# A change to a kernel

A Trainium2 kernel in raw Bass. Each change is traced through the code before it is run; then its result is given, and at the end why.

## The inputs

From the reference program:

~~~python
D_MODEL = 1024
BATCH = 1
SEQ = 1024
DEPTH = 2
DEC_BATCH = 8
DEC_SEQ = 4
PAST_LEN = 2048
PAGE_SIZE = 128
N_EVEN = (DEPTH + 1) // 2
N_ODD = DEPTH // 2
CONV_CH = D_MODEL // 2
CONV_W = 3
DA_HEADS = 4
DA_DIM = D_MODEL // (4 * DA_HEADS)
DA_WIDTH = 2 * DA_HEADS * DA_DIM
IN0 = 3 * CONV_CH + 3 * DA_WIDTH
ML_HEADS = 4
ML_DIM = D_MODEL // ML_HEADS
ML_CHUNK = 64
IN1 = 4 * D_MODEL + 2 * ML_HEADS
D_FF = -(-8 * D_MODEL // (3 * 256)) * 256
Q_BLOCK = 128
EPS = 1e-6
kernel_name = "hybrid_conv_diffattn_mlstm_decode_step"
_drawn_inputs = setup_inputs
def setup_inputs(seed: int = 0) -> dict:
    key = jax.random.key(seed)
    ks = jax.random.split(key, 24)
    n_pages = PAST_LEN // PAGE_SIZE
    n_used = DEC_BATCH * n_pages
    n_phys = n_used + n_used // 4
    def nrm(k, shape, scale):
        return jax.random.normal(k, shape, jnp.float32) * scale
    return {
        'x_prompt': nrm(ks[0], (BATCH, SEQ, D_MODEL), 1.0),
        'x_sample': nrm(ks[1], (DEC_BATCH, DEC_SEQ, D_MODEL), 1.0),
        'cache_k': nrm(ks[2], (N_EVEN, n_phys, PAGE_SIZE, DA_HEADS, 2 * DA_DIM), 1.0),
        'cache_v': nrm(ks[3], (N_EVEN, n_phys, PAGE_SIZE, DA_HEADS, 2 * DA_DIM), 1.0),
        'state_conv': nrm(ks[4], (N_EVEN, DEC_BATCH, CONV_W - 1, CONV_CH), 1.0),
        'state_C': nrm(ks[5], (N_ODD, DEC_BATCH, ML_HEADS, ML_DIM, ML_DIM), ML_DIM ** -0.5),
        'state_n': nrm(ks[6], (N_ODD, DEC_BATCH, ML_HEADS, ML_DIM), 1.0),
        'state_m': nrm(ks[7], (N_ODD, DEC_BATCH, ML_HEADS), 1.0),
        'page_table': jax.random.permutation(ks[8], n_phys)[:n_used].reshape(DEC_BATCH, n_pages).astype(jnp.int32),
        'norms': 1.0 + nrm(ks[9], (DEPTH, 4, D_MODEL), 0.05),
        'w_in0': nrm(ks[10], (N_EVEN, D_MODEL, IN0), D_MODEL ** -0.5),
        'conv_w0': nrm(ks[11], (N_EVEN, CONV_W, CONV_CH), CONV_W ** -0.5),
        'lam0': nrm(ks[12], (N_EVEN, 4, DA_DIM), 0.1),
        'subln_g0': 1.0 + nrm(ks[13], (N_EVEN, 2 * DA_DIM), 0.05),
        'w_out0': nrm(ks[14], (N_EVEN, D_MODEL, D_MODEL), D_MODEL ** -0.5),
        'w_in1': nrm(ks[15], (N_ODD, D_MODEL, IN1), D_MODEL ** -0.5),
        'b_if1': jnp.concatenate([nrm(ks[16], (N_ODD, ML_HEADS), 0.1),
                                  3.0 + nrm(ks[17], (N_ODD, ML_HEADS), 0.1)], axis=-1),
        'mh_g1': 1.0 + nrm(ks[18], (N_ODD, D_MODEL), 0.05),
        'w_out1': nrm(ks[19], (N_ODD, D_MODEL, D_MODEL), D_MODEL ** -0.5),
        'w_gu': nrm(ks[20], (DEPTH, D_MODEL, 2 * D_FF), D_MODEL ** -0.5),
        'w_down': nrm(ks[21], (DEPTH, D_FF, D_MODEL), D_FF ** -0.5),
    }
def setup_inputs(seed=0):
    import zlib
    import numpy as np
    out = dict(_drawn_inputs(seed))
    spreads = {}
    factors = {}
    for name, (base, spread) in spreads.items():
        noise = np.random.default_rng([zlib.crc32(name.encode()), seed]).standard_normal(out[name].shape)
        drawn = base * np.exp(spread * noise) if base else spread * noise
        out[name] = jnp.asarray(drawn.astype(out[name].dtype))
    for name, factor in factors.items():
        out[name] = (out[name] * factor).astype(out[name].dtype)
    return out
~~~

## The kernel

This version passes the check below. Parts that the changes do not touch are left out, as marked.

~~~python
import math
from contextlib import ExitStack
import concourse.bass as bass
from concourse import mybir
F32 = mybir.dt.float32
F16 = mybir.dt.float16
I32 = mybir.dt.int32
ALU = mybir.AluOpType
ACT = mybir.ActivationFunctionType
AX = mybir.AxisListType
ds = bass.ds
P = 128
# ... lines 13 to 15 left out
NB, NS = 8, 4
TS = NB * NS
T = SEQ + TS
GW = T // 3
NTT = SEQ // P + 1
# ... lines 21 to 28 left out
EPS = 1e-6
LAM_INIT = 0.8 - 0.6 * math.exp(0.0)
BIG = 1e30
MLD = 256
# ... lines 33 to 51 left out
def build(nc, x_p, x_s, cache_k, cache_v, state_conv, state_C, state_n, state_m, page_table, norms, w_in0,
# ... lines 53 to 55 left out
    with ctx:
# ... lines 57 to 65 left out
        ident = sb("ident", [P, P])
# ... lines 67 to 75 left out
        roots = sb("roots", [P, 4, NTT])
        ps = ctx.enter_context(nc.psum_tensor("ps", [P, 8, 512], F32))
# ... lines 78 to 84 left out
        def group(bank):
            return ps[:, bank:bank + 3, 0:GW]
# ... lines 87 to 90 left out
        def by3(row):
            return row.rearrange("p (g t) -> p g t", g=3)
# ... lines 93 to 105 left out
        evac = [sem("evac0"), sem("evac1")]
# ... lines 107 to 141 left out
        def load_tile(sp, c, r, src, kt, n=P, wait=True):
# ... lines 143 to 146 left out
            sp.dma_start(w_raw[:, s, 0:kt * n].rearrange("p (k n) -> p k n", k=kt), src).then_inc(w_loaded[s], 16)
        def split_hi(act, c, r, kt, n=P, first=False):
# ... lines 149 to 152 left out
            act.activation(w_split[:, s, 0, 0:kt * n], w_raw[:, s, 0:kt * n], ACT.Copy, scale=WS).then_inc(w_hi, 1)
# ... lines 154 to 158 left out
        def products(pe, c, r, x, kt, m=P, n=P, col=0, bank=None, signal=True, made=None):
            s = c % 2
            pe.wait_ge(w_ready, c + 1 + 2 * r)
            pe.wait_ge(evac[s], c // 2 + r)
# ... lines 163 to 175 left out
        GATES, QKVO, WO1 = FF0 + 60, FF0 + 61, FF0 + 93
# ... lines 177 to 180 left out
        def out_of_banks(c, r):
            return c // 2 + 1 + r
# ... lines 183 to 186 left out
        def add_squares(pool, n):
            for k in range(KD):
# ... lines 189 to 192 left out
                else:
                    pool.wait_ge(ssq_added, KD * n + k)
                    pool.tensor_tensor(ssq, ssq, sq[k % 2], ALU.add).then_inc(ssq_added, 1)
        def square(act, n, k, r, src):
            act.wait_ge(ssq_added, KD * n + k - 1 + 2 * r)
            act.activation(sq[k % 2], src, ACT.Square).then_inc(sq_ready, 1)
# ... lines 199 to 211 left out
        def act_roots(act, q, n):
            act.wait_ge(root_in, q + 1)
            act.activation(roots[:, 1, 0:n], roots[:, 0, 0:n], ACT.Abs_reciprocal_sqrt).then_inc(root_out, 1)
# ... lines 215 to 250 left out
        def dve_after(dve, chain, n, layer, which):
# ... lines 252 to 254 left out
            for k in range(KD):
                chain.link(dve.tensor_tensor(tmp[k % 2], ybuf[:, k, :], rs, ALU.mult))
                dve.scalar_tensor_tensor(hT[:, k, :], tmp[k % 2], gains[:, col + k:col + k + 1], hT[:, k, :],
                                         ALU.mult, ALU.add).then_inc(h_ready, 1)
        def dve_last(dve, chain):
            dve_roots(dve, chain, norm_q(7), norm_d(7), diag_row, T, D * EPS)
            rs = flat(root_bank(7), T).rearrange("p (a t) -> p a t", a=1)
            for a, b in ((0, 3 * P), (3 * P, 6 * P), (6 * P, T)):
                y = ybuf[:, :, a:b]
                chain.link(dve.tensor_tensor(y, y, rs[:, :, a:b].to_broadcast([P, KD, b - a]), ALU.mult))
                for k in range(KD):
                    g = gains[:, GN(1, 3) + k:GN(1, 3) + k + 1]
                    dve.scalar_tensor_tensor(hT[:, k, a:b], ybuf[:, k, a:b], g, hT[:, k, a:b], ALU.mult,
                                             ALU.add).then_inc(h_ready, 1)
# ... lines 269 to 281 left out
        def act_before(act, n, h0, m):
# ... lines 283 to 286 left out
            for k in range(KD):
                act.wait_ge(t_ready, KD * m + k + 1)
                act.activation(u[:, 0, k, :], tmp[k % 4], ACT.Copy).then_inc(u_hi, 1)
# ... lines 290 to 304 left out
        def act_project(act, c0, stage, kt_next):
            def tile(i, j, last):
                split_hi(act, c0 + j + 1, i, kt_next if last else KD)
                act.wait_ge(mm_done, at(c0 + j, i))
# ... lines 309 to 311 left out
                act.activation(yt, group(3 * ((c0 + j) % 2)), ACT.Copy,
                               scale=1 / WS).then_inc(evac[(c0 + j) % 2], 1)
                act.wait_ge(evac[(c0 + j) % 2], out_of_banks(c0 + j, i))
                act.wait_ge(ssq_added, KD * stage + j - 1 + 2 * i)
                alone(act)
                act.activation(by3(sq[j]), yt, ACT.Square).then_inc(sq_ready, 1)
# ... lines 318 to 337 left out
        def act_ffn(act, c0, layer, stage, more):
            for half_ in range(2):
                c, n0 = c0 + 30 * half_, 22 * layer + 11 * half_
                a, b = c % 2, (c + 1) % 2
                def gate_up(i, j, last):
                    split_hi(act, c + j + 1, i, KF if last else KD)
                    if j == 0:
                        act.wait_ge(mm_done, at(c, i))
                        act.wait_ge(evac[b], (c + 1) // 2 + i)
                        act.activation(by3(gate), group(3 * a), ACT.Silu, scale=1 / WS).then_inc(evac[a], 1)
                    else:
                        act.wait_ge(evac[b], out_of_banks(c + 1, i))
                        alone(act)
                        act.activation(hid[:, 0, ds(i, 1), :], one(hidf), ACT.Copy).then_inc(hid_hi, 1)
                over_pairs(act, 22, gate_up)
                def down(i, j, last):
# ... lines 354 to 357 left out
                    if half_ == 0:
                        act.wait_ge(mm_done, at(e, i))
                        alone(act)
                        act.activation(yt, group(3 * (e % 2)), ACT.Copy, scale=1 / WS).then_inc(evac[e % 2], 1)
                    else:
                        act.wait_ge(evac[e % 2], out_of_banks(e, i))
                        act.wait_ge(ssq_added, KD * stage + j - 1 + 2 * i)
                        alone(act)
                        act.activation(by3(sq[j]), yt, ACT.Square).then_inc(sq_ready, 1)
                over_pairs(act, 8, down)
        def dve_ffn(dve, c0, layer, more):
            for half_ in range(2):
                c, n0 = c0 + 30 * half_, 22 * layer + 11 * half_
                a, b = c % 2, (c + 1) % 2
                def gate_up(i, j, last):
# ... lines 373 to 376 left out
                    dve.wait_ge(evac[a], out_of_banks(c, i))
                    dve.wait_ge(hid_hi, n0 + i)
                    dve.wait_ge(hid_ready, n0 + i)
                    dve.scalar_tensor_tensor(by3(hidf), group(3 * b), 1 / WS, by3(gate),
                                             ALU.mult, ALU.mult).then_inc(evac[b], 1)
                    dve.wait_ge(evac[b], out_of_banks(c + 1, i))
# ... lines 383 to 386 left out
                def down(i, j, last):
# ... lines 388 to 394 left out
                    dve.scalar_tensor_tensor(yt, group(3 * (e % 2)), 1 / WS, yt,
                                             ALU.mult, ALU.add).then_inc(evac[e % 2], 1)
# ... lines 397 to 468 left out
        def act_proj0(act, chain):
            def qk(i, j, last):
                split_hi(act, QK + j + 1, i, KD)
                if j == 0:
                    act.wait_ge(mm_done, at(QK, i))
                    alone(act)
                    act.activation(qT[:, ds(i, 1), :].rearrange("p a (g t) -> p (a g) t", g=3), group(0), ACT.Copy,
                                   scale=1 / WS).then_inc(evac[0], 1)
            over_pairs(act, 8, qk)
            def v(i, j, last):
                split_hi(act, V + j + 1, i, KD)
                if j == 0:
                    act.wait_ge(mm_done, at(V, i))
                    alone(act)
                    act.activation(vT[:, ds(2 * i, 1), :].rearrange("p a (g t) -> p (a g) t", g=3), group(0),
                                   ACT.Copy, scale=1 / WS).then_inc(evac[0], 1)
            over_pairs(act, 4, v)
            with act.Fori(0, 2) as i:
                for m in range(6):
                    c, r = CXB + m, 3 * i
                    split_hi(act, c + 1, r, KD)
                    if m % 3 == 0:
                        act.wait_ge(mm_done, at(c, r))
                        act.wait_ge(gate_c_used, 2 * i + m // 3)
                        act.activation(by3(gate_c), group(3 * (c % 2)), ACT.Copy,
                                       scale=1 / WS).then_inc(evac[c % 2], 1)
                    if m % 3 == 2:
                        act.wait_ge(evac[c % 2], out_of_banks(c, r))
                        alone(act)
                        act.activation(mix[:, 0, ds(2 * i + m // 3, 1), :], one(y_b), ACT.Copy).then_inc(yb_hi, 1)
        def dve_proj0(dve, chain):
            def qk(i, j, last):
                split_lo(dve, QK + j + 1, i, KD)
                if j:
                    dve.wait_ge(mm_done, at(QK + 1, i))
                    dve.tensor_scalar(kT[:, ds(i, 1), :].rearrange("p a (g t) -> p (a g) t", g=3), group(3), 1 / WS,
                                      None, ALU.mult).then_inc(evac[1], 1)
            over_pairs(dve, 8, qk)
            def v(i, j, last):
                split_lo(dve, V + j + 1, i, KD)
                if j:
                    dve.wait_ge(mm_done, at(V + 1, i))
                    dve.tensor_scalar(vT[:, ds(2 * i + 1, 1), :].rearrange("p a (g t) -> p (a g) t", g=3), group(3),
                                      1 / WS, None, ALU.mult).then_inc(evac[1], 1)
            over_pairs(dve, 4, v)
            per = 2 * 7
            with dve.Fori(0, 2) as i:
                chain.enter(i, per)
                for m in range(6):
# ... lines 518 to 521 left out
                    if m % 3 == 1:
# ... lines 523 to 525 left out
                        dve.wait_ge(evac[(c - 1) % 2], out_of_banks(c - 1, r))
# ... lines 527 to 532 left out
                        dve.scalar_tensor_tensor(
                            conv_s_in[:, :, 2:6], ps[:, b + 2, SEQ - 2 * GW:GW].rearrange("p (b t) -> p b t", b=NB),
                            1 / WS, gate_c[:, SEQ:T].rearrange("p (b t) -> p b t", b=NB),
                            ALU.mult, ALU.mult).then_inc(evac[c % 2], 1)
                        dve.wait_ge(evac[c % 2], out_of_banks(c, r))
# ... lines 538 to 542 left out
                        for k in range(3):
# ... lines 544 to 552 left out
                            else:
                                chain.mark(dve.scalar_tensor_tensor(yp, xp, w, yp, ALU.mult, ALU.add))
                                dve.scalar_tensor_tensor(ys, xs, w, ys, ALU.mult, ALU.add).then_inc(gate_c_used, 1)
                    if m % 3 == 2:
# ... lines 557 to 561 left out
                        dve.scalar_tensor_tensor(by3(y_b), group(b), 1 / WS, by3(conv_y), ALU.mult,
                                                 ALU.mult).then_inc(evac[c % 2], 1)
                        dve.wait_ge(evac[c % 2], out_of_banks(c, r))
# ... lines 565 to 568 left out
        def pe_heads(pe):
            with pe.Fori(0, HEADS) as h:
                def transposes(src, n):
                    for tt in range(NTT):
                        w = P if tt < NTT - 1 else TS
                        ins = pe.transpose(ps[0:w, 4 + tt // 4, (tt % 4) * P:(tt % 4 + 1) * P],
                                           src[:, tt * P:tt * P + w], ident[:, :])
# ... lines 576 to 608 left out
                for i in range(8):
# ... lines 610 to 614 left out
                    for j in range(i + 1):
                        ins = pe.transpose(flat(4, 1024)[:, j * P:(j + 1) * P], prob[2 * (i % 2)][:, j * P:(j + 1) * P],
                                           ident[:, :])
# ... lines 618 to 623 left out
        def act_heads(act):
            with act.Fori(0, HEADS) as h:
                act.wait_ge(vk_t, 2 * h + 1)
                act.activation(v_nat, flat(4, 1024), ACT.Copy)
                act.activation(kv_s_nat[:, 1, ds(h, 1), :], ps[0:TS, 6:7, 0:P], ACT.Copy).then_inc(v_ev, 1)
# ... lines 629 to 638 left out
                def out(i):
                    act.wait_ge(pv_done, 8 * h + i + 1)
                    act.activation(att[:, i * P:(i + 1) * P], ps[:, 6 + i % 2, 0:P], ACT.Copy).then_inc(pv_ev, 1)
                for i in range(8):
# ... lines 643 to 648 left out
                    act.activation(prob_t[i % 2][:, 0:(i + 1) * P], flat(4, 1024)[:, 0:(i + 1) * P],
                                   ACT.Copy).then_inc(pt_ev, 1)
# ... lines 651 to 658 left out
                act.activation(mix[:, 0, ds(HC + h, 1), 0:SEQ], one(normed_h), ACT.Copy,
                               scale=gains[:, GS:GS + 1]).then_inc(mix_hi, 1)
        def dve_heads(dve, chain):
            per = 16 * 2 + 8 * 3 + 4
            with dve.Fori(0, HEADS) as h:
                chain.enter(h, per)
                def maxima(n):
# ... lines 666 to 668 left out
                    chain.link(dve.tensor_tensor(s[:, i * P:w], s[:, i * P:w], causal[:, :], ALU.add))
# ... lines 670 to 677 left out
                for i in range(8):
# ... lines 679 to 684 left out
                    dve.scalar_tensor_tensor(prob[a][:, 0:w], prob[a][:, 0:w], rl[:, 0:1], prob[a + 1][:, 0:w],
                                             ALU.mult, ALU.add).then_inc(w_comb, 1)
# ... lines 687 to 689 left out
                dve_roots(dve, chain, HEAD_Q + h, HEAD_D + 8 * h, diag_h, SEQ, P * EPS)
# ... lines 691 to 713 left out
        def pe_samples(pe):
            pe.wait_ge(kv_stored, 32 * HEADS)
            for b in range(NB):
                ins = pe.transpose(ps[0:TS, 7, 32 * b:32 * b + 32], smask[:, 32 * b:32 * b + 32], ident[0:TS, 0:TS])
            ins.then_inc(mask_t, 1)
            with pe.Fori(0, NB // 2) as i:
# ... lines 720 to 730 left out
                def key_page(f):
                    page_ready(f)
                    pe.wait_ge(kp_ev[f % 2], NPG * i + f // 2)
                    for h in range(HEADS):
                        ins = pe.transpose(ps[:, f % 2, h * P:(h + 1) * P], ring[:, f % RING, h * P:(h + 1) * P],
                                           ident[:, :])
# ... lines 737 to 750 left out
                def weights_t(b, half_):
# ... lines 752 to 754 left out
                    for q in range(PT_B if half_ else PT_A):
                        p = q + PT_A * half_
                        w = P if p < NPG else TS
                        ins = pe.transpose(ps[0:w, 7, q * TS:(q + 1) * TS], probs_s[b][:, p * P:p * P + w],
                                           ident[0:TS, 0:TS])
                    ins.then_inc(misc7_t, 1)
                def outputs_t(b):
# ... lines 762 to 764 left out
                    for h in range(HEADS):
                        ins = pe.transpose(ps[:, 7, 32 * h:32 * h + 32], o_nat[:, h * P:(h + 1) * P],
                                           ident[0:TS, 0:TS])
# ... lines 768 to 801 left out
        def act_samples(act):
            with act.Fori(0, NB // 2) as i:
# ... lines 804 to 811 left out
                for f in range(0, 2 * NPG, 2):
                    evac_page(act, i, f)
                    act.activation(k_page_t[0], ps[:, 0, :], ACT.Copy).then_inc(kp_ev[0], 1)
# ... lines 815 to 822 left out
            act.activation(mix[:, 0, HC:KD, SEQ:T], arena[:, 27, 0:P].rearrange("p (h t) -> p h t", h=HEADS), ACT.Copy,
                           scale=gains[:, GS:GS + 1]).then_inc(mix_hi, 1)
        def dve_samples(dve, chain):
# ... lines 826 to 833 left out
            with dve.Fori(0, NB // 2) as i:
# ... lines 835 to 854 left out
                def out(b):
                    dve.wait_ge(exps, 10 * i + 5 * (b + 1))
                    chain.link(dve.tensor_reduce(sm_rl[b], sm_sum[b], AX.X, ALU.add))
# ... lines 858 to 864 left out
                def out_t(b):
# ... lines 866 to 869 left out
                    dve.scalar_tensor_tensor(att_s[:, :, ds(8 * i + 4 * b, 4)], o[:, :, 4:8], neg_lam,
                                             o[:, :, 0:4], ALU.mult, ALU.add).then_inc(att_ready, 1)
# ... lines 872 to 878 left out
                for b in range(2):
                    bank7_done(b)
                    dve.tensor_tensor(own_s[b].rearrange("p (a t) -> p a t", a=1),
                                      ps[0:TS, 7, 0:TS].rearrange("p (a t) -> p a t", a=1),
                                      smask_n[:, ds(2 * i + b, 1), :], ALU.add).then_inc(misc7_ev, 1)
# ... lines 884 to 904 left out
            dve_roots(dve, chain, SAMPLE_Q, SAMPLE_D, arena[:, 26, P:2 * P], P, P * EPS)
# ... lines 906 to 913 left out
        q1, k1, v1, o1 = rows(8, 2), rows(10, 2), rows(12, 2), rows(14, 2)
        flat_rows = lambda a, n: rows(a, n).rearrange("p a t -> p (a t)")
        wk = flat_rows(16, 3)[:, 0:NTT * MLD].rearrange("p (c d) -> p c d", c=NTT)
        ML1 = MLD + 2
        vn = flat_rows(19, 3)[:, 0:NTT * ML1].rearrange("p (c e) -> p c e", c=NTT)
        hc = flat_rows(22, 3)[:, 0:NTT * MLD].rearrange("p (c e) -> p c e", c=NTT)
        m_bc, i_bc = arena[:, 25, :], arena[:, 27, :]
        state = [arena[:, 26, 2 * ML1 * i:2 * ML1 * (i + 1)].rearrange("p (k e) -> p k e", k=2) for i in range(2)]
        spare = flat_rows(16, 3)[:, NTT * MLD:]
        den_ = spare[:, 0:1]
        rec_ = [spare[:, 1 + i:2 + i] for i in range(2)]
        sums, neg_mean, sqs = (spare[:, 16 * i:16 * i + NTT] for i in (1, 2, 3))
        junk = spare[:, 64:64 + MLD]
# ... lines 927 to 934 left out
        wk_b = [hT[0:TS, 7, MLD * i:MLD * (i + 1)] for i in range(2)]
# ... lines 936 to 940 left out
        sel_h = sb("sel_h", [HEADS, P])
# ... lines 942 to 945 left out
        decay = sb("decay", [HEADS, 16])
        d_h = sb("d_h", [P, 16])
# ... lines 948 to 959 left out
        bc_t, bc_act, bc_dve = sem("bc_t"), sem("bc_act"), sem("bc_dve")
        kn_t, kn_ev, vn_t, vn_ev = sem("kn_t"), sem("kn_ev"), sem("vn_t"), sem("vn_ev")
# ... lines 962 to 971 left out
        mr_in, mr_out = sem("mr_in"), sem("mr_out")
        hs_ready = sem("hs_ready")
# ... lines 974 to 979 left out
        def pe_gates(pe):
            products(pe, GATES, 0, u, KD, m=HEADS, n=8, col=0, bank=0, signal=False,
                     made=lambda k: u_made(pe, 2, k))
            pe.wait_ge(evac[1], GATES // 2)
            products(pe, GATES, 0, u, KD, m=HEADS, n=8, col=HEADS, bank=3)
            pe.wait_ge(evac[0], GATES // 2 + 1)
            pe.wait_ge(rows_ready, 1)
            for k, src in enumerate((aa, we, e_row)):
                for c in range(NTT):
                    w = P if c < NTT - 1 else TS
                    ins = pe.transpose(ps[0:w, 6, (k * NTT + c) * HEADS:(k * NTT + c + 1) * HEADS],
                                       src[:, c * P:c * P + w], ident[0:HEADS, 0:HEADS])
            ins.then_inc(col_t, 1)
        def act_gates(act, chain):
            split_hi(act, QKVO, 0, KD)
            act.wait_ge(mm_done, GATES + 1)
            act.wait_ge(bif_loaded, 16)
            act.activation(by3(li), ps[0:HEADS, 0:3, 0:GW], ACT.Identity, scale=1 / WS, bias=b_if[:, 0:1])
            act.activation(by3(fx), ps[0:HEADS, 3:6, 0:GW], ACT.Identity, scale=1 / WS,
                           bias=b_if[:, 1:2]).then_inc(evac[0], 1)
# ... lines 1000 to 1005 left out
            act.activation(decay[:, :], decay[:, :], ACT.Exp)
            act.activation(e_row, mt, ACT.Exp, scale=-1.0).then_inc(rows_ready, 1)
        def dve_gates(dve, chain):
            split_lo(dve, QKVO, 0, KD)
# ... lines 1010 to 1016 left out
            dve.wait_ge(evac[0], GATES // 2 + 1)
# ... lines 1018 to 1021 left out
            chain.link(dve.tensor_tensor_scan(bc, reset, fl, 0.0, ALU.mult, ALU.add))
            chain.link(dve.tensor_tensor(aa, li, bc, ALU.subtract))
            dve.wait_ge(m0_loaded, 16)
            for c in range(8):
                m_c, a_c = m_row[:, c * P:(c + 1) * P], aa[:, c * P:(c + 1) * P]
                chain.link(dve.tensor_tensor_scan(m_c, a_c, a_c, m_prev[:, c:c + 1], ALU.max, ALU.max))
                if c < 7:
                    chain.link(dve.tensor_tensor(m_prev[:, c + 1:c + 2], bc[:, c * P + P - 1:c * P + P],
                                                 m_row[:, c * P + P - 1:c * P + P], ALU.add))
# ... lines 1031 to 1043 left out
            dve.tensor_tensor(decay[:, :], m_prev[:, :], m_last[:, :], ALU.subtract)
            chain.link(dve.tensor_tensor(mt, bc, m_row, ALU.add))
# ... lines 1046 to 1052 left out
            chain.mark(dve.memset(vn[:, :, MLD:ML1], 1.0))
            chain.sync()
        def head_src(h, m):
            return w_cols(w_in1[0], ds((m // 2) * D + (m % 2) * P + h * MLD, P))
        def act_mlstm(act, chain):
            per = 2 * NTT
# ... lines 1059 to 1069 stand in the diff
                    used = NB * h + (b - CSL + 1 if b >= CSL else 0)
                    act.wait_ge(inter_done, used)
                    act.wait_ge(cs_ready, used)
                    act.activation(cs[b % CSL][:, :, MLD:ML1], n_h[:, b, :].rearrange("p (k a) -> p k a", a=1).to_broadcast(
                        [P, 2, ML1 - MLD]), ACT.Copy).then_inc(nc_ready, 1)
                def statistics(c):
                    w = P if c < NTT - 1 else TS
                    act.wait_ge(hc_ready, NTT * h + c + 1)
                    chain.link(act.activation(junk[0:w, :], hc[0:w, c, :], ACT.Copy, accum_out=sums[0:w, c:c + 1]))
                    chain.link(act.activation(neg_mean[0:w, c:c + 1], sums[0:w, c:c + 1], ACT.Copy, scale=-1 / MLD))
                    act.activation(junk[0:w, :], hc[0:w, c, :], ACT.Square, bias=neg_mean[0:w, c:c + 1],
                                   accum_out=sqs[0:w, c:c + 1]).then_inc(stat_ready, 1)
                    act.wait_ge(stat_ready, NTT * h + c + 1)
                for m in range(8):
                    c, r_ = QKVO + m, 4 * h
                    split_hi(act, c + 1, r_, KD)
                    if m in (2, 3):
                        continue
                    act.wait_ge(mm_done, at(c, r_))
                    if m == 0:
                        act.wait_ge(hn_half, h)
# ... lines 1091 to 1099 stand in the diff
                act.activation(dec[0:TS, SEQ:SEQ + TS], dec[0:TS, SEQ:SEQ + TS], ACT.Exp,
                               scale=-1.0).then_inc(dec_ready, 1)
                for t in range(5):
                    tokens(t, hc)
# ... lines 1104 to 1108 left out
                act.wait_ge(mr_in, 2 * h + 1)
                act.activation(roots[:, 1, 0:8], roots[:, 0, 0:8], ACT.Abs_reciprocal_sqrt).then_inc(mr_out, 1)
# ... lines 1111 to 1113 left out
                act.wait_ge(mr_in, 2 * h + 2)
                act.activation(roots[0:TS, 1, 8:9], roots[0:TS, 0, 8:9], ACT.Abs_reciprocal_sqrt).then_inc(mr_out, 1)
                for k in range(2):
                    act.wait_ge(hs_t, 2 * h + k + 1)
                    alone(act)
                    act.activation(hn[:, 0, ds(2 * h + k, 1), :], one(flat(3 - 3 * k, T)), ACT.Copy,
                                   scale=g_h[:, k:k + 1]).then_inc(hn_hi, 1)
            chain.leave(HEADS)
        def pe_mlstm(pe):
            with pe.Fori(0, HEADS) as h:
                for m in range(8):
# ... lines 1125 to 1130 stand in the diff
                for src, bank in ((m_row, 0), (i_row, 3)):
                    for g in range(3):
# ... lines 1133 to 1151 stand in the diff
                pe.wait_ge(bc_act, h + 1)
                for c in range(NTT):
                    w = P if c < NTT - 1 else TS
                    for k in range(2):
                        ins = pe.matmul(ps[0:w, c // 4, (c % 4) * P:(c % 4) * P + w], k1[:, k, c * P:c * P + w],
# ... lines 1157 to 1170 stand in the diff
                    ins.then_inc(up_done, 1)
                def numerators(c):
                    if c == 0:
                        pe.wait_ge(sd_ready, h + 1)
                        pe.wait_ge(qi_ready, h + 1)
                        pe.wait_ge(vn_ev, 10 * h + 10)
# ... lines 1177 to 1183 left out
                    pe.matmul(o, sd[:, c * P:(c + 1) * P], vn[:, c, :], start=(c == 0), stop=True).then_inc(
# ... lines 1185 to 1190 left out
                pe.matmul(ps[0:TS, 2, 0:ML1], sd[0:TS, SEQ:SEQ + TS], vn[0:TS, 8, :], start=True, stop=False)
                for b in range(NB):
# ... lines 1193 to 1203 left out
                    for k in range(2):
                        ins = pe.matmul(ps[:, 3 + 2 * (b % 2) + k, 0:ML1], wk_b[b % 2][:, k * P:(k + 1) * P],
                                        vn[0:TS, 8, :], start=True, stop=True)
                    ins.then_inc(ups_done, 1)
                pe.wait_ge(hs_ready, 2 * h + 1)
                pe.wait_ge(n_made, h + 1)
                for k in range(2):
                    ins = pe.transpose(ps[0:1 + NB, 7, k * P:(k + 1) * P], n_new[:, k, :], ident[:, :])
                ins.then_inc(n_t, 1)
                for k in range(2):
                    for c in range(8):
                        pe.transpose(flat(3 - 3 * k, T)[:, c * P:(c + 1) * P], hc[:, c, k * P:(k + 1) * P], ident[:, :])
                pe.wait_ge(hs_ready, 2 * h + 2)
                alone(pe)
                for k in range(2):
                    pe.transpose(ps[:, 5 - 3 * k, 0:TS], hc[0:TS, 8, k * P:(k + 1) * P],
                                 ident[0:TS, 0:TS]).then_inc(hs_t, 1)
        def dve_mlstm(dve, chain):
            per = 3 * NTT + 2 * 4 + NB + 1
            with dve.Fori(0, HEADS) as h:
                chain.enter(h, per)
                dve.wait_ge(hn_done, h)
                dve.tensor_copy(sel_h[:, :].rearrange("p (a n) -> p a n", a=1), sel[:, ds(h, 1), :])
# ... lines 1227 to 1230 left out
                for m in range(8):
                    c, r_ = QKVO + m, 4 * h
                    split_lo(dve, c + 1, r_, KD)
                    if m in (2, 3):
                        dve.wait_ge(mm_done, at(c, r_))
# ... lines 1236 to 1253 stand in the diff
                    dve.scalar_tensor_tensor(dec[:, c * P:(c + 1) * P], m_bc[:, c * P:(c + 1) * P], a_h[:, 0, c:c + 1],
                                             dmask[:, :], ALU.subtract, ALU.max)
                dve.scalar_tensor_tensor(dec[0:TS, SEQ:SEQ + TS], m_bc[0:TS, SEQ:T], a_h[0:TS, 0, 8:9],
                                         dmask_s[:, :], ALU.subtract, ALU.max).then_inc(dx_ready, 1)
                dve.wait_ge(st_done, h + 1)
                for k in range(2):
                    ins = dve.tensor_tensor(q1[:, k, :], q1[:, k, :], i_bc, ALU.mult)
# ... lines 1261 to 1264 left out
                dve.wait_ge(kn_t, 5 * h + 5)
# ... lines 1266 to 1268 left out
                def outputs(c, bank):
                    w = P if c < NTT - 1 else TS
                    den, d_, r_ = ps[0:w, bank, MLD:MLD + 1], den_[0:w, :], rec_[c % 2][0:w, :]
                    chain.link(dve.tensor_tensor(d_, den, a_h[0:w, 2, c:c + 1], ALU.max))
                    chain.link(dve.scalar_tensor_tensor(d_, den, -1.0, d_, ALU.mult, ALU.max))
# ... lines 1274 to 1290 stand in the diff
                    if c >= 2:
                        dve.wait_ge(num_done, 8 * h + c)
                    if c == 0:
                        dve.wait_ge(state_stored, 16 * h)
                        dve.tensor_copy(state[1], up).then_inc(state_ready, 1)
                    else:
                        dve.wait_ge(state_ready, 8 * h + c)
                        dve.scalar_tensor_tensor(state[(c + 1) % 2], state[c % 2], d_h[:, c:c + 1], up, ALU.mult,
                                                 ALU.add).then_inc(state_ready, 1)
                for c in range(8):
                    next_state(c)
                    dve.wait_ge(num_done, 8 * h + c + 1)
                    outputs(c, 7 if c % 2 == 0 else 0)
                dve.wait_ge(state_ready, 8 * h + 8)
                dve.wait_ge(n_t, h)
# ... lines 1306 to 1312 stand in the diff
                    dve.tensor_scalar(wk_b[b % 2], wk[0:TS, 8, :], bmask[:, b:b + 1], None, ALU.mult).then_inc(
                        wkb_ready, 1)
                    dve.wait_ge(ups_done, NB * h + b + 1)
                    dve.wait_ge(cs_stored[b % 2], 16 * (NB // 2 * h + b // 2))
                    dve.scalar_tensor_tensor(cs_new[b % 2], cs[b % CSL], d_h[:, 8 + b:9 + b],
                                             ps[:, 3 + 2 * (b % 2):5 + 2 * (b % 2), 0:ML1], ALU.mult,
                                             ALU.add).then_inc(cs_ready, 1)
                    dve.wait_ge(cs_ready, NB * h + b + 1)
                    ins = dve.tensor_copy(n_new[:, :, 1 + b:2 + b], cs_new[b % 2][:, :, MLD:MLD + 1])
                    ins.then_inc(n_made, 1) if b == NB - 1 else chain.mark(ins)
                dve.wait_ge(inter_done, NB * h + NB)
                outputs(8, 2)
# ... lines 1325 to 1331 stand in the diff
                                                   hn[:, 0, ds(2 * h + k, 1), :], ALU.mult,
                                                   ALU.subtract).then_inc((hn_half, hn_done)[k], 1)
            chain.leave(HEADS)
        nat = arena[:, 27, :]
# ... lines 1336 to 1341 left out
        def _(sp):
            for tt in range(NTT):
                w = P if tt < NTT - 1 else TS
                src = x_p[0, tt * P:tt * P + w, :] if tt < NTT - 1 else x_s.rearrange("b t d -> (b t) d")
                sp.dma_start(arena[0:w, tt, 0:D], src).then_inc(x_loaded[tt], 16)
# ... lines 1347 to 1384 left out
            with sp.Fori(0, HEADS) as h:
                for m in range(8):
                    load_tile(sp, QKVO + m, 4 * h, head_src(h, m), KD)
# ... lines 1388 to 1398 left out
        def _(pool):
            chain = Chain(pool, pool_c)
            for t, v in ((ident, 0.0), (ones, 1.0), (causal, 0.0), (dmask, 0.0), (dmask_s, 0.0), (smask, 0.0),
# ... lines 1402 to 1407 left out
            where(ident[:, :], ALU.not_equal, 1.0, 0, [[-1, P]], 1)
# ... lines 1409 to 1434 left out
            def store_head(h):
                for ev, src, dst in ((v_ev, v_nat, v_p), (k_ev, k_nat, k_p)):
                    pool.wait_ge(ev, h + 1)
                    alone(pool)
                    pool.dma_start(dst[0, 0].rearrange("(c p) h e -> p c h e", p=P)[:, :, ds(h, 1), :],
                                   src.rearrange("p (c a e) -> p c a e", c=8, a=1)).then_inc(kv_stored, 16)
# ... lines 1441 to 1461 left out
            with pool.Fori(0, HEADS) as h:
                def state_of(a, b):
                    return a[0, b, ds(h, 1), :, :].rearrange("a (k p) e -> p (a k) e", p=P)
                def load(b):
                    pool.wait_ge(cs_ready, NB * h + (b - CSL + 1 if b >= CSL else 0))
                    alone(pool)
                    pool.dma_start(cs[b % CSL][:, :, 0:MLD], state_of(state_C, b)).then_inc(cs_loaded[b % CSL], 16)
# ... lines 1469 to 1472 left out
                pool.dma_start(state_of(C_p, 0), state[0][:, :, 0:MLD]).then_inc(state_stored, 16)
                for b in range(NB):
                    pool.wait_ge(cs_ready, NB * h + b + 1)
                    alone(pool)
                    pool.dma_start(state_of(C_s, b), cs_new[b % 2][:, :, 0:MLD]).then_inc(cs_stored[b % 2], 16)
# ... lines 1478 to 1499 left out
        def _(act):
# ... lines 1501 to 1504 left out
            for tt in range(NTT):
# ... lines 1506 to 1509 left out
                ins = act.activation(sq[tt % 2][0:w, 0:D], arena[0:w, tt, 0:D], ACT.Square,
                                     accum_out=roots[0:w, 3, tt:tt + 1])
# ... lines 1512 to 1516 left out
                act.activation(hT[:, :, tt * P:tt * P + w],
                               flat(2 * (tt % 3), 1024).rearrange("p (k t) -> p k t", t=P)[:, :, 0:w],
                               ACT.Copy).then_inc(x_ev[0], 1)
# ... lines 1520 to 1538 left out
            for tt in range(NTT):
                w = P if tt < NTT - 1 else TS
                act.wait_ge(y_t, tt + 1)
                act.activation(y_nat[0:w, tt, :], flat(3 + 2 * (tt % 2), 1024)[0:w, :], ACT.Copy).then_inc(y_ev, 1)
        @block.vector
        def _(dve):
            chain = Chain(dve, dve_c)
            chain.link(dve.memset(roots[:, :, :], 1.0))
# ... lines 1547 to 1550 left out
            dve.tensor_reduce(lam_e, lam_prod.rearrange("p (f d) -> p f d", f=2), AX.X, ALU.add).then_inc(lam_ready, 1)
# ... lines 1552 to 1554 left out
            dve.tensor_scalar(gains[:, GM:GM + 8], t[:, 64:72], math.sqrt(MLD), None, ALU.mult)
# ... lines 1556 to 1560 left out
            chain.link(dve.scalar_tensor_tensor(neg_lam, lam_e[:, 1:2], -LAM_INIT, lam_e[:, 0:1], ALU.add,
# ... lines 1562 to 1589 left out
        def _(pe):
            pe.wait_ge(const_ready, 1)
            pe.wait_ge(gain_loaded, 96)
            pe.transpose(ps[:, 7, 0:85], gains_nat, ident[0:85, 0:85])
            pe.transpose(ps[:, 7, 128:192], n_rows, ident[0:64, 0:64])
            for k in range(HC):
                ins = pe.transpose(ps[:, 7, 256 + 2 * NB * k:256 + 2 * NB * (k + 1)], sc_nat[:, k * P:(k + 1) * P],
                                   ident[0:2 * NB, 0:2 * NB])
            ins.then_inc(misc_t, 1)
            for tt in range(NTT):
# ... lines 1600 to 1603 left out
                for k in range(KD):
                    ins = pe.transpose(flat(2 * (tt % 3), 1024)[:, k * P:k * P + w],
                                       arena[0:w, tt, k * P:(k + 1) * P], ident[0:w, 0:w])
# ... lines 1607 to 1613 left out
            pe.wait_ge(evac[0], WO0 // 2)
            pe.wait_ge(evac[1], WO0 // 2)
            pe.wait_ge(mix_ready, HEADS)
            for k in range(HC):
                ins = pe.transpose(ps[0:2 + 2 * NB, 7, k * P:(k + 1) * P], conv_new[:, k, :], ident[:, :])
# ... lines 1619 to 1638 left out
            for tt in range(NTT):
# ... lines 1640 to 1643 left out
                for k in range(KD):
                    ins = pe.transpose(flat(3 + 2 * (tt % 2), 1024)[0:w, k * P:(k + 1) * P],
                                       hT[:, k, tt * P:tt * P + w], ident[:, :])
# ... lines 1647 to 1649 left out
OUTS = [(1, SEQ, D), (NB, NS, D), (1, 1, SEQ, HEADS, P), (1, 1, SEQ, HEADS, P), (1, 1, 2, CH),
        (1, 1, HEADS, MLD, MLD), (1, 1, HEADS, MLD), (1, 1, HEADS), (1, NB, NS, HEADS, P), (1, NB, NS, HEADS, P),
        (1, NB, 2, CH), (1, NB, HEADS, MLD, MLD), (1, NB, HEADS, MLD), (1, NB, HEADS)]
# ... lines 1653 to 1668 left out
~~~

## The check

Each version is built for the chip and then run in the instruction-level simulator with its race detector on. The run must end, and the outputs must be finite and agree with the reference within bounds. A version can fail by a data race, a semaphore race, a deadlock, NaN or inf, wrong values, a read of memory that it has not written, or a refusal by the build. The simulator fills memory that was never written with NaN and refuses most reads of bytes that still belong to an earlier tile.

## Change 1, to the kernel above

~~~diff
--- before.py
+++ after.py
@@ -1059,11 +1059,11 @@
             with act.Fori(0, HEADS) as h:
                 chain.enter(h, per)
                 def tokens(t, out):
-                    n = t if out is vn else 5 + t
+                    n, bank = (t, 7) if out is vn else (5 + t, 7 - t % 2)
                     act.wait_ge(vn_t, 10 * h + n + 1)
                     if t < 4:
                         act.activation(out[:, 2 * t:2 * t + 2, 0:MLD],
-                                       ps[:, 7, :].rearrange("p (a e) -> p a e", a=2), ACT.Copy).then_inc(vn_ev, 1)
+                                       ps[:, bank, :].rearrange("p (a e) -> p a e", a=2), ACT.Copy).then_inc(vn_ev, 1)
                     else:
                         act.activation(out[0:TS, 8, 0:MLD], ps[0:TS, 7, 0:MLD], ACT.Copy).then_inc(vn_ev, 1)
                 def normaliser(b):
@@ -1091,9 +1091,10 @@
                     dst = {0: q1, 4: v1, 6: o1}[m - m % 2][:, m % 2, :]
                     act.activation(by3(dst), group(3 * (c % 2)), ACT.Sigmoid if m >= 6 else ACT.Copy,
                                    scale=1 / WS).then_inc(evac[c % 2], 1)
+                tokens(0, vn)
                 act.wait_ge(bc_t, 3 * h + 1)
                 act.activation(by3(m_bc), group(0), ACT.Copy).then_inc(bc_act, 1)
-                for t in range(5):
+                for t in range(1, 5):
                     tokens(t, vn)
                 act.wait_ge(dx_ready, h + 1)
                 act.activation(dec[:, 0:SEQ], dec[:, 0:SEQ], ACT.Exp, scale=-1.0)
@@ -1125,6 +1126,17 @@
                     if m < 2:
                         pe.wait_ge((hn_half, hn_done)[m], h)
                     products(pe, QKVO + m, 4 * h, u, KD)
+                def tokens(t, src, bank, done):
+                    for tt in range(2 * t, min(2 * t + 2, NTT)):
+                        w = P if tt < NTT - 1 else TS
+                        for k in range(2):
+                            o = (tt % 2) * MLD + k * P
+                            ins = pe.transpose(ps[0:w, bank, o:o + P], src[:, k, tt * P:tt * P + w], ident[:, :])
+                    ins.then_inc(done, 1)
+                pe.wait_ge(evac[0], out_of_banks(QKVO + 5, 4 * h))
+                pe.wait_ge(evac[1], out_of_banks(QKVO + 4, 4 * h))
+                tokens(0, k1, 6, kn_t)
+                tokens(0, v1, 7, vn_t)
                 pe.wait_ge(selh_ready, h + 1)
                 pe.wait_ge(evac[0], out_of_banks(QKVO + 7, 4 * h))
                 pe.wait_ge(evac[1], out_of_banks(QKVO + 6, 4 * h))
@@ -1133,19 +1145,9 @@
                         ins = pe.matmul(ps[:, bank + g, 0:GW], sel_h[:, :], src[:, g * GW:(g + 1) * GW],
                                         start=True, stop=True)
                     ins.then_inc(bc_t, 1)
-                pe.matmul(ps[:, 6, 0:16], sel_h[:, :], decay[:, :], start=True, stop=True).then_inc(bc_t, 1)
-                def tokens(t, src, bank, done):
-                    for tt in range(2 * t, min(2 * t + 2, NTT)):
-                        w = P if tt < NTT - 1 else TS
-                        for k in range(2):
-                            o = (tt % 2) * MLD + k * P
-                            ins = pe.transpose(ps[0:w, bank, o:o + P], src[:, k, tt * P:tt * P + w], ident[:, :])
-                    ins.then_inc(done, 1)
-                for t in range(5):
-                    if t == 0:
-                        pe.wait_ge(bc_dve, 2 * h + 2)
-                    else:
-                        pe.wait_ge(kn_ev, 5 * h + t)
+                pe.matmul(ps[:, 5, 400:416], sel_h[:, :], decay[:, :], start=True, stop=True).then_inc(bc_t, 1)
+                for t in range(1, 5):
+                    pe.wait_ge(kn_ev, 5 * h + t)
                     tokens(t, k1, 6, kn_t)
                     pe.wait_ge(vn_ev, 10 * h + t)
                     tokens(t, v1, 7, vn_t)
@@ -1157,14 +1159,19 @@
                                         q1[:, k, c * P:c * P + w], start=(k == 0), stop=(k == 1))
                 ins.then_inc(st_done, 1)
                 for t in range(5):
-                    pe.wait_ge(vn_ev, 10 * h + 5 + t)
-                    tokens(t, o1, 7, vn_t)
+                    if t == 1:
+                        pe.wait_ge(kn_ev, 5 * h + 5)
+                    else:
+                        pe.wait_ge(vn_ev, 10 * h + 5 + max(t - 1, 0))
+                    tokens(t, o1, 7 - t % 2, vn_t)
                 pe.wait_ge(kn_ev, 5 * h + 5)
                 pe.wait_ge(vn_ev, 10 * h + 5)
-                pe.wait_ge(bc_dve, 2 * h + 1)
+                pe.wait_ge(bc_dve, 2 * h + 2)
                 def update(c):
                     if c >= 2:
                         pe.wait_ge(state_ready, 8 * h + c - 1)
+                    if c == 1:
+                        pe.wait_ge(vn_ev, 10 * h + 10)
                     for k in range(2):
                         ins = pe.matmul(ps[:, 3 + 2 * (c % 2) + k, 0:ML1], wk[:, c, k * P:(k + 1) * P], vn[:, c, :],
                                         start=True, stop=True)
@@ -1236,18 +1243,21 @@
                         dve.tensor_scalar(by3(k1[:, m % 2, :]), group(3 * (c % 2)), MLD ** -0.5 / WS, None,
                                           ALU.mult).then_inc(evac[c % 2], 1)
                 dve.wait_ge(selh_ready, h + 1)
-                dve.wait_ge(bc_t, 3 * h + 2)
-                dve.tensor_copy(by3(i_bc), group(3)).then_inc(bc_dve, 1)
-                dve.wait_ge(bc_t, 3 * h + 3)
-                dve.tensor_copy(d_h[:, :], ps[:, 6, 0:16]).then_inc(bc_dve, 1)
-                dve.wait_ge(bc_dve, 2 * h + 2)
-                for t in range(5):
+                def weighted_keys(t):
                     dve.wait_ge(kn_t, 5 * h + t + 1)
                     for tt in range(2 * t, min(2 * t + 2, NTT)):
                         w = P if tt < NTT - 1 else TS
                         ins = dve.tensor_scalar(wk[0:w, tt, :], ps[0:w, 6, (tt % 2) * MLD:(tt % 2 + 1) * MLD],
                                                 a_h[0:w, 1, tt:tt + 1], None, ALU.mult)
                     ins.then_inc(kn_ev, 1)
+                weighted_keys(0)
+                dve.wait_ge(bc_t, 3 * h + 2)
+                dve.tensor_copy(by3(i_bc), group(3)).then_inc(bc_dve, 1)
+                dve.wait_ge(bc_t, 3 * h + 3)
+                dve.tensor_copy(d_h[:, :], ps[:, 5, 400:416]).then_inc(bc_dve, 1)
+                dve.wait_ge(bc_dve, 2 * h + 2)
+                for t in range(1, 5):
+                    weighted_keys(t)
                 dve.wait_ge(bc_act, h + 1)
                 dve.wait_ge(vn_t, 10 * h + 5)
                 for c in range(8):
@@ -1274,17 +1284,18 @@
                     chain.link(dve.reciprocal(r_, d_))
                     dve.scalar_tensor_tensor(hc[0:w, c, :], ps[0:w, bank, 0:MLD], r_, hc[0:w, c, :], ALU.mult,
                                              ALU.mult).then_inc(hc_ready, 1)
-                def normed(c0, c1, w, n):
+                def variances(c0, c1, w):
                     dve.wait_ge(stat_ready, NTT * h + c1)
+                    dve.tensor_scalar(roots[0:w, 0, c0:c1], sqs[0:w, c0:c1], MLD * EPS, None, ALU.add).then_inc(
+                        mr_in, 1)
+                def deviations(c0, c1, w, n):
                     x, y, z = (roots[0:w, i, c0:c1] for i in range(3))
-                    dve.tensor_scalar(x, sqs[0:w, c0:c1], MLD * EPS, None, ALU.add).then_inc(mr_in, 1)
                     dve.wait_ge(mr_in, 2 * h + n + 1)
                     dve.wait_ge(mr_out, 2 * h + n + 1)
                     newton(dve, chain, x, y, z)
-                    for c in range(c0, c1):
-                        ins = dve.tensor_scalar(hc[0:w, c, :], hc[0:w, c, :], neg_mean[0:w, c:c + 1],
-                                                roots[0:w, 2, c:c + 1], ALU.add, ALU.mult)
-                    ins.then_inc(hs_ready, 1)
+                def scaled(c, w):
+                    return dve.tensor_scalar(hc[0:w, c, :], hc[0:w, c, :], neg_mean[0:w, c:c + 1],
+                                             roots[0:w, 2, c:c + 1], ALU.add, ALU.mult)
                 def next_state(c):
                     dve.wait_ge(up_done, 8 * h + c + 1)
                     up = ps[:, 3 + 2 * (c % 2):5 + 2 * (c % 2), 0:ML1]
@@ -1306,7 +1317,13 @@
                 chain.mark(dve.tensor_copy(n_new[:, :, 0:1], state[0][:, :, MLD:MLD + 1]))
                 for b in range(NB):
                     if b == 2:
-                        normed(0, 8, P, 0)
+                        variances(0, 8, P)
+                    if b == 3:
+                        deviations(0, 8, P, 0)
+                    for c in (2 * b - 8, 2 * b - 7) if b >= 4 else ():
+                        ins = scaled(c, P)
+                    if b == NB - 1:
+                        ins.then_inc(hs_ready, 1)
                     if b >= 2:
                         dve.wait_ge(ups_done, NB * h + b - 1)
                     dve.wait_ge(kn_ev, 5 * h + 5)
@@ -1325,7 +1342,9 @@
                 dve.wait_ge(n_t, h + 1)
                 dve.wait_ge(n_stored, 32 * h)
                 dve.tensor_copy(n_nat, ps[0:1 + NB, 7, 0:MLD]).then_inc(n_ev, 1)
-                normed(8, 9, TS, 1)
+                variances(8, 9, TS)
+                deviations(8, 9, TS, 1)
+                scaled(8, TS).then_inc(hs_ready, 1)
                 for k in range(2):
                     dve.wait_ge(hn_hi, 2 * h + k + 1)
                     dve.scalar_tensor_tensor(hn[:, 1, ds(2 * h + k, 1), :], one(flat(3 - 3 * k, T)), g_h[:, k:k + 1],
~~~

### Trace

1. The diff, hunk by hunk.
 - act `tokens`: for `out is hc`, bank becomes `7 - t % 2` for t<4; t=4 still reads bank 7.
 - act: `tokens(0, vn)` moves ahead of the `bc_t` wait and the `m_bc` copy.
 - pe: `tokens(0, k1, 6)` and `tokens(0, v1, 7)` move before the broadcasts, behind waits on `evac[0]` and `evac[1]`; the decay matmul goes from bank 6 cols 0:16 to bank 5 cols 400:416; the `bc_dve >= 2h+2` wait before key tokens goes.
 - pe: o1 tokens alternate banks 7 and 6 with new waits; `bc_dve` wait before `update` rises to 2h+2; `update(1)` waits `vn_ev >= 10h+10`.
 - dve: `weighted_keys(0)` goes before the `i_bc` copy; `d_h` is read from bank 5.
 - dve: `normed` splits into `variances`, `deviations`, `scaled`, spread over b=2..7; the tail does the same for chunk 8.

2. Early PE tokens need k1 and v1 complete. Tiles QKVO+0..7 are q1, k1, v1, o1 in pairs: m=2,3 k1 on dve, m=4,5 v1 on act. With QKVO = FF0+61 and GATES = FF0+60, the use of `evac[1]` at GATES//2 and `evac[0]` at GATES//2+1 shows GATES even and QKVO odd. So m=5 is an even tile (evac[0]) and m=4 an odd tile (evac[1]). `out_of_banks(c, r) = c//2+1+r`. The waits on QKVO+5 and QKVO+4 name the correct parity. The counts: m=3 is even and precedes m=5 on evac[0]; m=2 is odd and precedes m=4. Can another increment stand in? m=7's evac[0] needs act after m=5; m=3's increment is required before PE's products for m=5 through `pe.wait_ge(evac[s], c//2+r)`. So both v1 halves and both k1 halves are written.

3. Banks 6 and 7 at the early tokens. Groups are banks 0..2 and 3..5, so products m=6,7 do not touch 6 or 7. Bank 6 was last used in head h-1 for o1 tokens t=1,3, then by left-out lines; `numerators` outputs use banks 7 and 0 by `outputs(c, 7 if c % 2 == 0 else 0)`, samples use 3..6 (`3 + 2*(b%2)+k`) and 2, n_t uses bank 7, the transposes of hc use 0..5 and bank 5-3k. Bank 6 cs updates of head h-1, b=7, were read by dve before `cs_ready`, and `hn_half`/`hn_done` waits at m=0,1 follow them. Bank 7 n_t was read by `n_ev` on dve before `hn_half`. `pe.wait_ge((hn_half, hn_done)[m], h)` therefore covers both for h≥1. For h=0, bank 6 held `col_t` gate transposes. Their reader is in left-out dve lines; the readers produce a_h sources, in dve_gates, before dve_mlstm. dve then increments evac for m=2,3, which PE waits for through m=4/5, so dve order covers it. In-order issue on dve is strict FIFO.

4. PE instruction order and deadlock. PE waits evac of m=4,5 (act), emits tokens, waits `selh_ready` and evac of m=6,7. act: m loop runs all eight tiles with evac for 6 and 7 requiring PE products, issued already. Then act waits `vn_t >= 10h+1`, produced by PE's early token. PE goes on to broadcasts without waiting on `vn_ev`. No cycle. dve: after the m loop, `weighted_keys(0)` waits `kn_t >= 5h+1`: emitted early. `a_h` must be ready: `a_h` writes are in the left-out lines 1227-1230, with the wait on `selh_ready` still printed before.

 Can dve's weighted_keys(0) overwrite `wk` while older readers exist? wk rows 16..18 are read by `update(c)` of h-1 and wk_b for c=8; `hn_done` ordering precedes. The old code had the same write after `bc_t`. PE's evac m-chain starts after `hn_half` and passes the `hn_done` wait at m=1, and kn_t follows. For `spare`, separate columns. act's `vn` early write: vn read by PE's h-1 ups; PE emits vn_t later, in order. Fine.

5. Decay in bank 5 cols 400:416. Group width GW = (1024+32)/3 = 352, so i_row fills bank 5 cols 0:352 and decay sits at 400:416, disjoint. start=True on decay clears written-bits of bank 5; i_row's group was start and stop in one matmul, data stays. But the collision: decay matmul writes bank 5 while dve reads `group(3)` (banks 3..5) for i_bc after `bc_t >= 3h+2`. The third bc_t increment is on the decay matmul itself, and nothing orders PE's decay write against dve's read, which begins as soon as bc_t reaches 3h+2. Formerly decay was in bank 6, apart from group(3). The Trainium skill's PSUM page states that a TensorE write and a VectorE read in one bank × quadrant at once raise PSUM_COLLISION, disjoint columns included, and that guarding must be by bank. The question is whether something closes it.

6. Test the closing lines. PE: `ins.then_inc(bc_t, 1)` for bank 3 group, then immediately `pe.matmul(ps[:, 5, 400:416], ...)` with no wait between. dve: after `weighted_keys(0)`, `dve.wait_ge(bc_t, 3 * h + 2)` then `dve.tensor_copy(by3(i_bc), group(3))`. The wait is for 3h+2, not 3h+3. For h=0: bc_t=1 after bank 0..2, 2 after banks 3..5, 3 after decay. dve may start at 2 and reads bank 5 over 352 of its columns. Decay writes all 128 partitions of bank 5. The two are unordered: neither engine waits for the other. In timing, the decay matmul ends shortly after, while the copy reaches bank 5 only after 704 elements; dve may also be late because of weighted_keys(0). A detector based on ordering flags it regardless if it works by bank; if it works by bytes, cols 352..399 separate them.

7. o1 tokens. act evacuates t=0..3 from 7,6,7,6, then 7. PE: t=0 waits `vn_ev >= 10h+5` (v tokens done, bank 7 free). t=1 waits `kn_ev >= 5h+5`: bank 6 free after all keys. t=2 waits 10h+6: t=0 evacuated. t=3 waits 10h+7: t=1 evacuated. t=4 waits 10h+8: t=2 evacuated. Correct. t=1 into bank 6 while act reads 7 is a different bank. The semaphore vn_t is incremented by PE in order. `hc` written before use by outputs: later `numerators` waits 10h+10, and outputs wait on num_done.

8. update banks: c=0 uses 3,4; c=1 uses 5,6. Banks 3,4,5 freed by `bc_dve >= 2h+2`; bank 6 was last read by act's o1 t=3 (10h+9), and `vn_ev >= 10h+10` before c=1 covers it. Scores use banks 0..2, with `bc_act`.

9. Norm split. `variances` at b=2 increments mr_in to 2h+1; act answers with mr_out after statistics; `deviations` at b=3 waits it. act between: `normaliser(b)` calls in lines left out could wait on cs_ready; the printed line `used` for b≥CSL waits `cs_ready >= b-CSL+1`, and dve gives cs_ready of b=0..2 before b=3. Formerly dve waited at b=2, so progress asked of act is less strict. Chain counts: links inside `newton` are unchanged and in the same order relative to each other; `per` stands, since `scaled` and `variances` use no link. At b=3 newton's links interleave with marks, total equal. scaled for b=4..7 covers c=0..7, `hs_ready` on the last; dve FIFO completes earlier ones. `roots[:,2]` is read by scaled at b=4, after b=3's later ops with waits between. `sqs` and `neg_mean` for chunk 8 come from act columns 8, disjoint; `outputs(8)` writes hc chunk 8.

10. The one unclosed pair is the decay matmul into bank 5 against the `i_bc` copy. It arises in every head with no wait in either direction, and the rule is per bank, not per byte. All other moved reads have ordering lines. The forecast is a PSUM bank conflict reported as a race; the remaining doubt is whether the detector works on bytes only.

Verdict before the run: it fails with a data race (chance of passing: 24 in 100).

### Result

The version failed with a data race.

~~~text
PsumBankConflict: PSUM bank conflict (core 0): DVE READ(ps) and the earlier PE WRITE(ps) both use PSUM bank 5, partitions 0-31, and nothing orders them: the earlier instruction is PE instruction #9871 and engine DVE is only synchronized with PE instructions through #9870.
Prior Instruction I-11371 :  PE Matmult out=[dt.float32@ps_set+2960:[[4096, 128], [1, 16]]] in=[dt.float32@decay_set:[[16, 4], [1, 16]], dt.float32@sel_h_set:[[128, 4], [1, 128]]] start_tensor_calc=True stop_tensor_calc=True tile_size=(32, 128) tile_position=(0, 0)  update:S[bc_t]++1
Current Instruction I-5713 : DVE TensorCopy wait:S[bc_t]>=R[DVE_tmp_5710] out=[dt.float32@arena_set+28512:[[29568, 128], [1, 1056]]] in=[dt.float32@ps_set+1536:[[4096, 128], [512, 3], [1, 352]]]  update:S[bc_dve]++1
  F
~~~

## Trying a fix

Steps 5 and 6 found it: the prior PE Matmult, with the `bc_t` increment, writes decay at bank 5, offset 2960 = 5*512 + 400; the current DVE TensorCopy reads `group(3)` from 1536. Its wait covers PE through #9870, not decay's #9871. It must count `3 * h + 3`.

~~~diff
--- before.py
+++ after.py
@@ -1252,7 +1252,6 @@
                     ins.then_inc(kn_ev, 1)
                 weighted_keys(0)
-                dve.wait_ge(bc_t, 3 * h + 2)
+                dve.wait_ge(bc_t, 3 * h + 3)
                 dve.tensor_copy(by3(i_bc), group(3)).then_inc(bc_dve, 1)
-                dve.wait_ge(bc_t, 3 * h + 3)
                 dve.tensor_copy(d_h[:, :], ps[:, 5, 400:416]).then_inc(bc_dve, 1)
                 dve.wait_ge(bc_dve, 2 * h + 2)
~~~

Both DVE reads of bank 5 now follow the decay matmul, while decay stays there and the early tokens remain. PE issues all three `bc_t` increments without waiting on `bc_dve`, so no cycle arises, and no count changes. PE's later `bc_dve` wait for `2 * h + 2` still guards `update`. What remains is a second fault hidden by this one, chiefly bank 6 or bank 7 readers in left-out lines, or the split normalisation. Chance of passing: 87 in 100.

The patched version passed the check.

The pass confirms that waiting for the third `bc_t` increment closes the reported conflict, and the simulator shows no second fault behind it; the patched version was not run on a chip. The patch cures the fault. It gives up only the possible overlap of the `i_bc` copy with the decay matmul and keeps the rest of the change. The early tokens and the split normalisation were run only together, so neither is proven alone.

## Why change 1 failed

The rule that decides the case is per bank and quadrant, as the Trainium skill's PSUM page states, so disjoint columns do not help. Before the change the same early wait was safe, because decay wrote bank 6, outside `group(3)`. Matmuls complete in program order, so the later count covers the `i_row` products too. On a chip that page reports `PSUM_COLLISION` and mostly wrong read data for such a pair when it overlaps.

The trace in hindsight. Steps 5 and 6 decided it, and both hold: they place both accesses in bank 5 and find no wait that orders them. Step 3 misstates one thing that does not change the outcome: bank 6 is not last used in head h-1 by the o1 tokens and left-out lines, because the printed `update(c)` with odd c and the sample products with odd b write it later; the step names the sample products itself but leaves out `update(c)`. The result settles the doubt left open in steps 6 and 10: the detector objects although columns 352 to 399 lie between the two ranges. Step 3 rests on left-out lines for the reader of the `col_t` transposes, step 4 for the writers of `a_h`, and step 9 for the `normaliser` calls. The patched version keeps those moves and passed, so the simulator found no fault there.

To carry over. When a matmul output moves into unused columns of another PSUM bank, check every other engine's access to any column of that bank in the quadrants the matmul writes: unless PE waits for that access before it issues the moved matmul, a wait satisfied one increment before that matmul no longer suffices, even with disjoint columns.
